# Trunk blocks: the previous block's final norm split over two projection steps, block 2's FFN tail run like blocks 0 and 1, and a shorter attention window

A Trainium2 kernel in Tile, reviewed for correctness before it was run.

## The reference

~~~python
import math
import jax, jax.numpy as jnp
from jax import lax
import numpy as np
D_MODEL = 1024
BATCH = 1
SEQ = 2048
DEPTH = 1
CHUNK = 64
MIX_WIDTH = D_MODEL
CONV_A_WIDTH = D_MODEL // 4
CONV_A_K = 3
CONV_B_WIDTH = D_MODEL // 4
CONV_B_K = 31
SB_HEAD_DIM = 64
SB_HEADS = (MIX_WIDTH - CONV_A_WIDTH - CONV_B_WIDTH) // SB_HEAD_DIM
SB_WIDTH = SB_HEADS * SB_HEAD_DIM
SB_BLOCK = 128
D_FF = 4 * D_MODEL
IN_COLS = 3 * CONV_A_WIDTH + 2 * CONV_B_WIDTH + 3 * SB_WIDTH
RMS_EPS = 1e-6
LN_EPS = 1e-5
kernel_name = "hymba_style_conv_stickbreaking_hybrid"
def _rmsnorm(x, g):
    xf = x.astype(jnp.float32)
    y = xf * lax.rsqrt(jnp.mean(xf * xf, axis=-1, keepdims=True) + RMS_EPS)
    return (y * g.astype(jnp.float32)).astype(x.dtype)
def _layernorm(x, g, b):
    xf = x.astype(jnp.float32)
    mu = jnp.mean(xf, axis=-1, keepdims=True)
    var = jnp.mean(jnp.square(xf - mu), axis=-1, keepdims=True)
    y = (xf - mu) * lax.rsqrt(var + LN_EPS)
    return (y * g.astype(jnp.float32) + b.astype(jnp.float32)).astype(x.dtype)
def _causal_dwconv(x, w):
    k, c = w.shape
    return lax.conv_general_dilated(
        x, w[:, None, :].astype(x.dtype),
        window_strides=(1,), padding=((k - 1, 0),),
        dimension_numbers=("NWC", "WIO", "NWC"),
        feature_group_count=c)
def _stick_breaking(q, k, v):
    t_len = q.shape[2]
    scale = 1.0 / math.sqrt(q.shape[-1])
    outs = []
    for q0 in range(0, t_len, SB_BLOCK):
        kv_len = q0 + SB_BLOCK
        qb = q[:, :, q0:kv_len]
        kb = k[:, :, :kv_len]
        vb = v[:, :, :kv_len]
        z = jnp.einsum("bhqd,bhkd->bhqk", qb, kb).astype(jnp.float32) * scale
        t_idx = q0 + jnp.arange(SB_BLOCK)[:, None]
        s_idx = jnp.arange(kv_len)[None, :]
        mask = s_idx < t_idx
        log_beta = jax.nn.log_sigmoid(z)
        log_1m = jnp.where(mask, log_beta - z, 0.0)
        suffix = lax.cumsum(log_1m, axis=3, reverse=True) - log_1m
        a = jnp.where(mask, jnp.exp(log_beta + suffix), 0.0)
        outs.append(jnp.einsum("bhqk,bhkd->bhqd", a.astype(v.dtype), vb))
    return jnp.concatenate(outs, axis=2)
def _layer(x, g_attn, w_in, w_conv_a, w_conv_b, b_conv_b, ln_b_g, ln_b_b, w_out,
           g_ffn, w_ff1, w_ff2):
    bsz, t_len, _ = x.shape
    h = _rmsnorm(x, g_attn)
    p = h @ w_in
    o0 = 0
    def take(n):
        nonlocal o0
        s = p[..., o0:o0 + n]
        o0 += n
        return s
    a_b = take(CONV_A_WIDTH)
    a_c = take(CONV_A_WIDTH)
    a_h = take(CONV_A_WIDTH)
    b_glu = take(2 * CONV_B_WIDTH)
    q = take(SB_WIDTH)
    k = take(SB_WIDTH)
    v = take(SB_WIDTH)
    y_a = a_b * _causal_dwconv(a_c * a_h, w_conv_a)
    g = b_glu[..., :CONV_B_WIDTH] * jax.nn.sigmoid(b_glu[..., CONV_B_WIDTH:])
    g = _causal_dwconv(g, w_conv_b) + b_conv_b
    y_b = jax.nn.silu(_layernorm(g, ln_b_g, ln_b_b))
    def heads(t):
        return t.reshape(bsz, t_len, SB_HEADS, SB_HEAD_DIM).transpose(0, 2, 1, 3)
    o = _stick_breaking(heads(q), heads(k), heads(v))
    y_c = o.transpose(0, 2, 1, 3).reshape(bsz, t_len, SB_WIDTH)
    x = x + jnp.concatenate([y_a, y_b, y_c], axis=-1) @ w_out
    h2 = _rmsnorm(x, g_ffn)
    x = x + jnp.square(jax.nn.relu(h2 @ w_ff1)) @ w_ff2
    return x
def setup_inputs(seed: int = 0) -> dict:
    key = jax.random.key(seed)
    ks = jax.random.split(key, 14)
    f32 = jnp.float32
    def nrm(k, shape, scale):
        return jax.random.normal(k, shape, f32) * scale
    return {
        "x": nrm(ks[0], (BATCH, SEQ, D_MODEL), 1.0),
        "g_attn": 1.0 + nrm(ks[1], (DEPTH, D_MODEL), 0.02),
        "w_in": nrm(ks[2], (DEPTH, D_MODEL, IN_COLS), D_MODEL ** -0.5),
        "w_conv_a": nrm(ks[3], (DEPTH, CONV_A_K, CONV_A_WIDTH), CONV_A_K ** -0.5),
        "w_conv_b": nrm(ks[4], (DEPTH, CONV_B_K, CONV_B_WIDTH), CONV_B_K ** -0.5),
        "b_conv_b": nrm(ks[5], (DEPTH, CONV_B_WIDTH), 0.02),
        "ln_b_g": 1.0 + nrm(ks[6], (DEPTH, CONV_B_WIDTH), 0.02),
        "ln_b_b": nrm(ks[7], (DEPTH, CONV_B_WIDTH), 0.02),
        "w_out": nrm(ks[8], (DEPTH, MIX_WIDTH, D_MODEL), MIX_WIDTH ** -0.5),
        "g_ffn": 1.0 + nrm(ks[9], (DEPTH, D_MODEL), 0.02),
        "w_ff1": nrm(ks[10], (DEPTH, D_MODEL, D_FF), D_MODEL ** -0.5),
        "w_ff2": nrm(ks[11], (DEPTH, D_FF, D_MODEL), D_FF ** -0.5),
        "g_final": 1.0 + nrm(ks[12], (D_MODEL,), 0.02),
    }
def reference(x, g_attn, w_in, w_conv_a, w_conv_b, b_conv_b, ln_b_g, ln_b_b, w_out,
              g_ffn, w_ff1, w_ff2, g_final):
    for l in range(DEPTH):
        x = _layer(x, g_attn[l], w_in[l], w_conv_a[l], w_conv_b[l], b_conv_b[l],
                   ln_b_g[l], ln_b_b[l], w_out[l], g_ffn[l], w_ff1[l], w_ff2[l])
    return _rmsnorm(x, g_final)
_drawn_inputs = setup_inputs
def setup_inputs(seed=0):
    import zlib
    import numpy as np
    out = dict(_drawn_inputs(seed))
    spreads = {}
    factors = {'g_attn': 2.87,
     'b_conv_b': 16.888,
     'ln_b_g': 64.0,
     'ln_b_b': 64.0,
     'g_ffn': 10.94,
     'g_final': 8.27}
    for name, (base, spread) in spreads.items():
        noise = np.random.default_rng([zlib.crc32(name.encode()), seed]).standard_normal(out[name].shape)
        drawn = base * np.exp(spread * noise) if base else spread * noise
        out[name] = __import__('jax').numpy.asarray(drawn.astype(out[name].dtype))
    for name, factor in factors.items():
        out[name] = (out[name] * factor).astype(out[name].dtype)
    return out
~~~

## The kernel before

This version passed the check below.

Parts that the change does not touch are left out, as marked.

~~~python
from contextlib import ExitStack
import concourse.bass as bass
import concourse.tile as tile
from concourse import mybir
from concourse.masks import make_identity
F32 = mybir.dt.float32
F32R = mybir.dt.float32r
I32 = mybir.dt.int32
AF = mybir.ActivationFunctionType
ALU = mybir.AluOpType
PSUM = bass.MemoryType.PSUM
DRAM = bass.MemoryType.DRAM
P = 128
S = 2048
D = 1024
DC = D // P
TB = 512
H = 8
HD = 64
FF = 4096
FC = FF // P
G = 4
HP = 200
LEFT = (0, 0, 0, 1, 0, 0, 0, 1)
RMS_EPS = 1e-6
LN_EPS = 1e-5
UNITS = ["G0", "G1", "A0", "A1", "A2", "K0", "K1", "Q0", "Q1", "V0", "V1"]
def f(ap):
    return ap.bitcast(F32)
class Side:
    def __init__(self, gen):
        self.gen, self.done, self.live = gen, 0.0, True
    def advance(self, upto):
        while self.live and self.done < upto:
            try:
                c = next(self.gen)
            except StopIteration:
                self.live = False
                return
            if c is None:
                return
            self.done += c
def weave(main, sides):
    done = 0.0
    sides = [(s, s.done, cost, t0, t1, last) for s, cost, t0, t1, last in sides]
# ... lines 46 to 51 left out
class Trunk:
# ... lines 53 to 67 left out
    def mm3(self, ps, items, start=True, stop=True):
        n = len(items)
        for k, (wh, wl, xh, xl) in enumerate(items):
            self.nc.tensor.matmul(ps, wh, xh, start=start and k == 0, stop=False)
        for wh, wl, xh, xl in items:
            self.nc.tensor.matmul(ps, wl, xh, start=False, stop=False)
        for k, (wh, wl, xh, xl) in enumerate(items):
            self.nc.tensor.matmul(ps, wh, xl, start=False, stop=stop and k == n - 1)
    def rsqrt(self, ss, scale, eps, cols=slice(0, 4)):
        nc, pool = self.nc, self.tiny
        y = pool.tile([P, 4], F32, name="rs_y", tag="rs_y", bufs=6)
        v = pool.tile([P, 4], F32, name="rs_v", tag="rs_v")[:, cols]
        hv = pool.tile([P, 4], F32, name="rs_h", tag="rs_h")[:, cols]
        t = pool.tile([P, 4], F32, name="rs_t", tag="rs_t")[:, cols]
# ... lines 82 to 85 left out
        else:
            nc.vector.scalar_tensor_tensor(v, ss[:, cols], scale, eps[:, cols], op0=ALU.mult, op1=ALU.add)
        nc.vector.tensor_scalar(hv, v, -0.5, None, op0=ALU.mult)
        nc.vector.tensor_scalar(yi, v.bitcast(I32), 1, None, op0=ALU.logical_shift_right)
        nc.vector.tensor_scalar(yi, yi, -1, 0x5F3759DF, op0=ALU.mult, op1=ALU.add)
        for _ in range(3):
# ... lines 92 to 107 left out
    def psum(self, name, tag):
        return self.ps.tile([P, TB], F32, name=name, tag=tag, bufs={"d": 4, "z": 2, "q": 1, "o": 1}[tag])
    def small(self, name, bufs=2):
        return self.tiny.tile([P, 4], F32, name=name, tag=name, bufs=bufs)
    def consts(self, ctx):
        nc, tc, a = self.nc, self.tc, self.a
        c = self.c = ctx.enter_context(tc.tile_pool(name="consts", bufs=1))
        self.tiny = ctx.enter_context(tc.tile_pool(name="tiny", bufs=2))
        self.ps = ctx.enter_context(tc.tile_pool(name="ps", bufs=1, space=PSUM))
        self.dr = ctx.enter_context(tc.tile_pool(name="dr", bufs=1, space=DRAM))
        self.gvec = {}
        t = c.tile([P, DC], F32, name="g_attn")
        nc.scalar.dma_start(t, a["g_attn"].rearrange("(d p) -> p d", p=P))
        self.gvec["g_attn"] = t
        self.gt = c.tile([P, 2, 30], F32, name="gt")
        self.ut = c.tile([P, 2, 2], F32, name="ut")
        nc.vector.memset(self.gt, 0.0)
        nc.vector.memset(self.ut, 0.0)
        self.ident = c.tile([P, P], F32, name="ident")
        make_identity(nc, self.ident)
        self.ones2 = c.tile([P, 2], F32, name="ones2")
        nc.vector.memset(self.ones2, 1.0)
        self.avg = c.tile([P, P], F32, name="avg")
        nc.vector.memset(self.avg, 1.0 / 256.0)
        self.KQ = self.dr.tile([H // 2, 2, P, 3, S], F32, name="KQ")
        self.VS = self.dr.tile([H, S, 2 * HD], F32, name="VS")
        self.Y = self.dr.tile([D, S], F32, name="Y")
        self.split_w = {n: self.dr.tile([k, 2, P, 2, DC // 2, P], F32, name="s_" + n) for n, k in (("w_out", DC), ("w1", FC))}
        self.split_w["w2"] = self.dr.tile([FC // G, DC // 2, P, 2, G, 2, P], F32, name="s_w2")
    def vectors(self):
        nc, tc, a, c = self.nc, self.tc, self.a, self.c
        for name in ("g_ffn", "g_final"):
            t = c.tile([P, DC], F32, name=name)
            self.dma(t, a[name].rearrange("(d p) -> p d", p=P))
            self.gvec[name] = t
        self.wa = c.tile([P, 2, 3], F32, name="wa")
        self.dma(self.wa, a["w_conv_a"].rearrange("(c p) k -> p c k", p=P))
        self.wb = c.tile([P, 2, 31], F32, name="wb")
        self.dma(self.wb, a["w_conv_b"].rearrange("(c p) k -> p c k", p=P))
        self.vb = {}
        for name in ("b_conv_b", "ln_b_g", "ln_b_b"):
            t = c.tile([P, 2], F32, name=name)
            self.dma(t, a[name].rearrange("(c p) -> p c", p=P))
            self.vb[name] = t
    def attention_consts(self, ctx):
        nc = self.nc
        c = ctx.enter_context(self.tc.tile_pool(name="aconsts", bufs=1))
        self.d1 = c.tile([P, 16, 33], F32, name="d1")
        nc.vector.memset(self.d1, 0.0)
        nc.vector.memset(self.d1[:, :, 32:33], 1.0)
    def p_pools(self, ctx):
        tc = self.tc
        self.wp = ctx.enter_context(tc.tile_pool(name="wp", bufs=1))
        self.xp = ctx.enter_context(tc.tile_pool(name="xp", bufs=1))
        self.st = ctx.enter_context(tc.tile_pool(name="st1", bufs=1))
        self.raw1 = ctx.enter_context(tc.tile_pool(name="raw1", bufs=1))
        self.mx = ctx.enter_context(tc.tile_pool(name="mx", bufs=1))
    def make_h(self, hf, tb, eng):
        nc = self.nc
        g = 2 * hf + tb
        ss = self.mx.tile([P, TB], F32, name="ss", tag="ss", bufs=2)
        for d in range(DC):
            t = self.rp.tile([P, TB], F32, name="xraw", tag="raw", bufs=self.rb)
            self.dma(t, self.a["xT"][d * P : (d + 1) * P, g * TB : (g + 1) * TB])
            gv = self.gvec["g_attn"][:, d : d + 1]
            hi = self.xp.tile([P, TB], F32R, name=f"xh{tb}_{d}", tag=f"xh{tb}", bufs=DC)
            lo = self.xp.tile([P, TB], F32R, name=f"xl{tb}_{d}", tag=f"xl{tb}", bufs=DC)
# ... lines 175 to 184 left out
    def norm_x(self, g):
        with self.tc.high_priority(offset=HP):
            self.norm_x_(g)
    def norm_x_(self, g):
# ... lines 189 to 191 left out
        R = self.mx.tile([P, TB], F32, name="R", tag="Rs", bufs=3)
        nc.scalar.activation(R, self.spread(y, tag), AF.Copy)
        self.R[g], self.rv[g] = R, y
    def w_load(self, n):
        for _ in self.w_steps(n):
            pass
    def w_steps(self, n):
        u = n % len(UNITS)
        lo = self.wp.tile([P, DC, 256], F32R, name=f"wl{n}", tag="wl", bufs=2)
        hi = self.wp.tile([P, DC, 256], F32R, name=f"wh{n}", tag="wh", bufs=2)
        for q in range(4):
            qs = slice(2 * q, 2 * q + 2)
            t = self.rp.tile([P, TB], F32, name="wraw", tag="raw", bufs=self.rb).rearrange("p (d c) -> p d c", d=2)
# ... lines 205 to 212 left out
    def p_start(self):
        nc = self.nc
        ws = [self.w_steps(0), self.w_steps(1)]
        for tb, units in ((0, (0, 1)), (1, (0,))):
            xs = self.make_h(0, tb, nc.vector)
            tiles = {(u, s): self.psum("ps_p", "dz"[tb]) for u in units for s in range(2)}
            for d in range(DC):
                next(xs)
                if tb == 0 and d % 2 == 0:
                    for w in ws:
                        next(w)
                for (u, sub), ps in tiles.items():
                    wh, wl, xh, xl = self.p_items(u, sub, tb, d)
                    nc.tensor.matmul(ps, wh, xh, start=d == 0, stop=False)
                    nc.tensor.matmul(ps, wl, xh, start=False, stop=False)
                    nc.tensor.matmul(ps, wh, xl, start=False, stop=d == DC - 1)
            for it in [xs] + ws:
                for _ in it:
                    pass
            if tb == 0:
                self.vectors()
# ... lines 234 to 236 left out
    def p_evac(self, hf, u, sub, tb, ps):
# ... lines 238 to 241 left out
        R = self.R[gtb]
        sig, ca = self.sig, self.ca
        if kind[0] == "G":
            c = u
            if sub == 0:
                t = mx.tile([P, TB], F32, name="sig", tag="sig", bufs=2)
# ... lines 248 to 251 left out
            else:
                g = mx.tile([P, 30 + TB], F32, name=f"g{c}_{gtb}", tag="g", bufs=4)
# ... lines 254 to 257 left out
        elif kind[0] == "A":
            c, role = divmod(2 * (u - 2) + sub, 3)
            if role == 0:
                t = mx.tile([P, TB], F32, name="ac", tag="sig", bufs=2)
# ... lines 262 to 264 left out
            elif role == 1:
                ub = mx.tile([P, 2 + TB], F32, name=f"u{c}_{gtb}", tag="u", bufs=2)
# ... lines 267 to 269 left out
                t = mx.tile([P, TB], F32, name="ca", tag="ca", bufs=2)
                nc.vector.tensor_scalar(t, ub[:, 0:TB], self.wa[:, c, 0:1], None, op0=ALU.mult)
                for k in (1, 2):
                    nc.vector.scalar_tensor_tensor(t, ub[:, k : k + TB], self.wa[:, c, k : k + 1], t, op0=ALU.mult, op1=ALU.add)
                nc.gpsimd.tensor_tensor(t, t, R, op=ALU.mult)
                ca[c, tb] = t
            else:
                y = self.st.tile([P, TB], F32, name="ya", tag="y", bufs=2)
                nc.vector.tensor_tensor(y, ps, ca[c, tb], op=ALU.mult)
                self.dma(self.Y[c * P : (c + 1) * P, ts], y)
        else:
            t = self.st.tile([P, TB], F32, name="kq", tag="y", bufs=2)
            nc.vector.tensor_tensor(t, ps, R, op=ALU.mult)
            hi = self.st.tile([P, TB], F32R, name="khi", tag="hi", bufs=self.sb)
            lo = self.st.tile([P, TB], F32R, name="klo", tag="lo", bufs=self.sb)
# ... lines 285 to 294 left out
    def p_v(self, hf, u, tb):
# ... lines 296 to 298 left out
        for b in range(4):
            ps = self.psum("ps_v", "d")[:, :256]
            bs = slice(b * P, (b + 1) * P)
            for d in range(DC):
                xh, xl = self.xh[tb][d][:, bs], self.xl[tb][d][:, bs]
                nc.tensor.matmul(ps, xh, hi[:, d, :], start=d == 0, stop=False)
                nc.tensor.matmul(ps, xh, lo[:, d, :], start=False, stop=False)
                nc.tensor.matmul(ps, xl, hi[:, d, :], start=False, stop=d == DC - 1)
            vt = self.st.tile([P, TB], F32R, name="vt", tag="hi", bufs=self.sb).rearrange("p (h a c) -> p h a c", h=4, a=2)
            pv = ps.rearrange("p (h c) -> p h c", h=4)
# ... lines 309 to 318 left out
    def p_half(self, hf):
# ... lines 320 to 324 left out
        for u, tb in order:
            n = hf * nu + u
            if (tb == 0 or (hf, u) == (0, 1)) and n + 1 < 2 * nu and n + 1 not in self.w:
                self.w_load(n + 1)
            if UNITS[u][0] == "V":
                yield from self.p_v(hf, u, tb)
            else:
                for sub in range(2):
                    ps = self.psum("ps_p", "d")
                    self.mm3(ps, [self.p_items(n, sub, tb, d) for d in range(DC)])
                    if 2 * hf + tb not in self.R:
                        self.norm_x(2 * hf + tb)
                    self.p_evac(hf, u, sub, tb, ps)
                    yield 5.2
            if hf == 0 and u == nu - 1:
                for _ in self.make_h(1, tb, self.nc.gpsimd):
                    pass
    def mixer_b(self, hf):
        nc = self.nc
        for tb in (2 * hf, 2 * hf + 1):
            acc = []
            for c in range(2):
                while (c, tb) not in self.g:
                    yield None
                g = self.g[c, tb]
                t = self.mx.tile([P, TB], F32, name=f"cb{c}", tag="cb", bufs=2)
                nc.vector.tensor_scalar(t, g[:, 0:TB], self.wb[:, c, 0:1], self.vb["b_conv_b"][:, c : c + 1], op0=ALU.mult, op1=ALU.add)
                for k in range(1, 31):
                    nc.vector.scalar_tensor_tensor(t, g[:, k : k + TB], self.wb[:, c, k : k + 1], t, op0=ALU.mult, op1=ALU.add)
                    if k % 3 == 0:
                        yield 1.8
                acc.append(t)
            mean = self.psum("ps_mean", "q")
            for c in range(2):
                nc.tensor.matmul(mean, self.avg, acc[c], start=c == 0, stop=c == 1)
            sqs = []
            for c in range(2):
                nc.vector.tensor_tensor(acc[c], acc[c], mean, op=ALU.subtract)
                sq = self.mx.tile([P, TB], F32, name="sq", tag="sq", bufs=2)
                nc.scalar.activation(sq, acc[c], AF.Square)
                sqs.append(sq)
            yield 1.8
# ... lines 367 to 369 left out
            R = self.spread(yv, "q")
            for c in range(2):
                gg, bb = self.vb["ln_b_g"][:, c : c + 1], self.vb["ln_b_b"][:, c : c + 1]
                nc.vector.tensor_tensor(acc[c], acc[c], R, op=ALU.mult)
                s = self.mx.tile([P, TB], F32, name="sq", tag="sq", bufs=2)
                nc.scalar.activation(s, acc[c], AF.Sigmoid, bias=bb, scale=gg)
                nc.scalar.activation(acc[c], acc[c], AF.Identity, bias=bb, scale=gg)
                y = self.st.tile([P, TB], F32, name="yb", tag="y", bufs=2)
                nc.gpsimd.tensor_tensor(y, acc[c], s, op=ALU.mult)
                self.dma(self.Y[256 + c * P : 256 + (c + 1) * P, tb * TB : (tb + 1) * TB], y)
                yield 1.8
# ... lines 381 to 383 left out
    def a_load(self, h, i):
        q0 = TB * i
        pool = self.at
        g = {"h": h, "i": i}
        t = pool.tile([P, 3, TB], F32R, name="KQd", tag="KQd", bufs=self.ab["KQd"])
# ... lines 389 to 392 left out
    def v_load(self, g):
        pool, i = self.at, g["i"]
        q0 = TB * i
        vs = self.VS[g["h"]]
        g["Vd0"] = pool.tile([P, 2, P], F32R, name="Vd0", tag="Vd0", bufs=1)
        self.load_r(g["Vd0"], vs[q0 : q0 + 256].rearrange("(p j) c -> p j c", j=2))
        g["Vd1"] = pool.tile([P, 4, P], F32R, name="Vd1", tag="Vl", bufs=self.ab["Vl"])
        self.load_r(g["Vd1"], vs[q0 : q0 + TB].rearrange("(p j) c -> p j c", j=4))
    def a_z(self, g, parts):
        nc = self.nc
        z = self.ps.tile([P, TB], F32, name="ps_z", tag="z", bufs=2)
        n = len(parts)
        for k, (keys, qc, oc) in enumerate(parts):
            nc.tensor.matmul(z[:, oc], keys, g["qh"][:, qc], start=k == 0, stop=False)
            nc.tensor.matmul(z[:, oc], keys, g["ql"][:, qc], start=False, stop=k == n - 1)
        return z
    def a_diag(self, z, n):
        nc, pool, ab = self.nc, self.at, self.ab
        t = pool.tile([P, TB], F32, name="A0", tag="A0", bufs=ab["A0"])
        om = pool.tile([P, TB], F32, name="om", tag="om", bufs=ab["om"])
# ... lines 413 to 421 left out
    def a_pass1(self, g):
        nc, pool, i = self.nc, self.at, g["i"]
        ab = self.ab
        lo, hi2 = slice(0, 256), slice(256, 512)
        def new(name, bufs, shape=(P, TB), dt=F32):
            return pool.tile(list(shape), dt, name=name, tag=name, bufs=bufs)
        if i:
            g["Kl"] = pool.tile([P, self.kmax], F32R, name="Kl", tag="Kl", bufs=self.ab["Kl"])
# ... lines 430 to 444 left out
        R = new("R", 2)
# ... lines 446 to 454 left out
        yield 1
        tot = self.a_cross_a(g, Rd, None)
        if not i:
            return
        J = 4 * i
        kl = g["Kl"][:, : TB * i].rearrange("c (p j) -> c p j", j=J)
        full = slice(0, TB)
        R = None
        for j in range(J - 1, -1, -1):
            z = self.a_z(g, [(kl[:, :, j], full, full)])
            t = new("A0", ab["A0"])
            if R is None:
                nc.scalar.activation(t, z, AF.Sigmoid, scale=0.125)
                R = new("R", 2)
                nc.scalar.activation(R, z, AF.Sigmoid, scale=-0.125)
            else:
# ... lines 471 to 475 left out
                R = Rn
# ... lines 477 to 479 left out
    def a_cross_a(self, g, R, seed):
        nc, pool = self.nc, self.at
        T = pool.tile([P, 16, 33], F32, name="T", tag="T", bufs=1)
        nc.gpsimd.memset(T[:, :, 32:33], 0.0)
        nc.vector.transpose(T[:, :, 0:32], R)
        O = pool.tile([P, 16, 33], F32, name="O", tag="O", bufs=1)
        fl = lambda x: x.rearrange("p a b -> p (a b)")[:, ::-1]
        nc.vector.tensor_tensor_scan(fl(O), fl(T), fl(self.d1), 1.0, op0=ALU.mult, op1=ALU.add)
        C = self.tiny.tile([P, 16], F32, name="C", tag="C", bufs=3)
        if seed is None:
            nc.gpsimd.memset(C[96:128], 1.0)
        else:
            nc.vector.tensor_copy(C[96:128], seed)
        for a in (2, 1, 0):
            s, d = slice(32 * a + 32, 32 * a + 64), slice(32 * a, 32 * a + 32)
            nc.vector.tensor_tensor(C[d], C[s], O[s, :, 0], op=ALU.mult)
        tot = None
        if seed is None:
            tot = self.tiny.tile([32, 16], F32, name="tot", tag="tot", bufs=2)
# ... lines 499 to 501 left out
        if seed is None:
            g["Qd"] = pool.tile([P, TB], F32, name="Qd", tag="Qd", bufs=self.ab["Qd"])
# ... lines 504 to 507 left out
    def a_pass2(self, g):
        nc, pool, i, h, ab = self.nc, self.at, g["i"], g["h"], self.ab
        self.v_load(g)
        o = self.ps.tile([P, TB], F32, name="ps_o", tag="o", bufs=1)
        if i:
            Ql = self.ps.tile([P, TB], F32, name="ps_q", tag="q", bufs=1)
            nc.vector.transpose(Ql, g["qt"])
        n = 3 + 4 * i
        Vl = None
        late = []
        for k in range(n):
            t = g["A0"][k]
            lo = pool.tile([P, TB], F32R, name="Alo", tag="Alo", bufs=self.ab["Alo"])
            hi = pool.tile([P, TB], F32R, name="Ahi", tag="Ahi", bufs=self.ab["Ahi"])
# ... lines 522 to 531 left out
            self.split(hi, lo, t, "pool")
            v = None
            if k >= 3:
                j = 4 * i - 1 - (k - 3)
                if j % 4 == 3:
                    Vl = pool.tile([P, 4, P], F32R, name="Vl", tag="Vl", bufs=ab["Vl"])
# ... lines 538 to 546 left out
        tmp = pool.tile([P, TB], F32, name="otmp", tag="om", bufs=ab["om"])[:HD]
        nc.scalar.activation(tmp, o[HD:P], AF.Copy)
        y = self.st.tile([P, TB], F32, name="yc", tag="y", bufs=self.ab["yc"])[:HD]
# ... lines 550 to 553 left out
    def a_av(self, g, o, n, k, v, hi, lo):
        nc = self.nc
        if k < 3:
            oc = slice(0, 256) if k == 0 else slice(256, 512)
            for b in range(2):
                v = g["Vd0"][:, 1 - b, :] if k == 0 else g["Vd1"][:, 5 - 2 * k - b, :]
                for x, xx in enumerate((hi, lo)):
                    nc.tensor.matmul(
                        o[:, oc],
                        v,
                        xx[:, 256 * b : 256 * b + 256],
                        start=k == 0 and b == 0 and x == 0,
                        stop=k == n - 1 and b == 1 and x == 1,
                    )
        else:
            nc.tensor.matmul(o, v, hi, start=False, stop=False)
            nc.tensor.matmul(o, v, lo, start=False, stop=k == n - 1)
    def attention(self, groups):
        prev = None
        nxt = self.a_load(*groups[0])
        for n in range(len(groups) + 1):
            g, nxt = nxt, None
            p1 = self.a_pass1(g) if g else iter(())
            p2 = self.a_pass2(prev) if prev else iter(())
            n1 = 3 + 4 * g["i"] if g else 0
            n2 = 3 + 4 * prev["i"] if prev else 0
            d1 = d2 = 0.0
            live1, live2 = g is not None, prev is not None
            loaded = False
            while live1 or live2:
                if live2 and (not live1 or d2 * max(n1, 1) <= d1 * max(n2, 1)):
                    try:
                        next(p2)
                        d2 += 1
                        yield 0.5
                    except StopIteration:
                        live2 = False
                elif live1:
                    try:
                        next(p1)
                        d1 += 1
                        yield 0.5
                    except StopIteration:
                        live1 = False
                if not loaded and self.ab["KQd"] > 1 and d1 >= n1 / 2 and n + 1 < len(groups):
                    nxt = self.a_load(*groups[n + 1])
                    loaded = True
            if not loaded and n + 1 < len(groups):
                nxt = self.a_load(*groups[n + 1])
            prev = g
    def piece(self, name, tb, t, parts, at):
        first = {"w_out": 0, "w1": 0, "w2": 1}[name]
        if tb <= first:
            for part, src in parts:
                raw = self.hp.tile([P, TB], F32, name="wraw", tag="xt", bufs=self.xb)
                self.dma(raw, src)
                self.split(part(t[:, 0]), part(t[:, 1]), raw)
        if tb == first:
            self.dma(self.split_w[name][at], t)
        elif tb > first:
            self.dma(t, self.split_w[name][at])
    def unit(self, name, c, tb, bufs):
        pieces = []
        for q in range(2):
            t = self.hp.tile([P, 2, DC // 2, P], F32R, name="w1", tag="w1", bufs=bufs)
            src = self.a[name][c][:, 4 * q : 4 * q + 4].rearrange("p d c -> p (d c)")
            self.piece(name, tb, t, [(lambda x: x.rearrange("p d c -> p (d c)"), src)], (c, q))
            pieces.append(t)
        return lambda d: (pieces[d // 4][:, 0, d % 4, :], pieces[d // 4][:, 1, d % 4, :])
    def w2_piece(self, g, q, tb, bufs):
        t = self.hp.tile([P, 2, G, 2, P], F32R, name="w2", tag="w2", bufs=bufs)
        parts = []
        for n in range(G // 2):
            part = lambda x, n=n: x[:, 2 * n : 2 * n + 2].rearrange("p u d c -> p (u d c)")
            parts.append((part, self.a["w2"][g, q, :, n]))
        self.piece("w2", tb, t, parts, (g, q))
        return t
    def square_sum(self, ss, t, d):
        nc = self.nc
        if d == 0:
            nc.scalar.activation(ss, t, AF.Square)
        else:
            sq = self.hp.tile([P, TB], F32, name="sq", tag="ot", bufs=self.ob)[:, : t.shape[1]]
            nc.scalar.activation(sq, t, AF.Square)
            nc.vector.tensor_tensor(ss, ss, sq, op=ALU.add)
    def y_order(self, tb):
        return (0, 1, 6, 7, 2, 3, 4, 5) if tb == 3 else (0, 1, 6, 2, 3, 4, 5, 7)
    def y_load(self, tb, ms):
        ts = slice(tb * TB, (tb + 1) * TB)
        for m in ms:
            t = self.hp.tile([P, TB], F32, name="yraw", tag="xt", bufs=self.xb)
            self.dma(t, self.Y[m * P : (m + 1) * P, ts])
            self.yraw[tb, m] = t
    def block(self, tb, before):
        nc, a, hp = self.nc, self.a, self.hp
        w1b, w2b = 4, 3
        ts = slice(tb * TB, (tb + 1) * TB)
        w1, w2, nw2 = {}, {}, [0]
        def need1(c):
            if c < FC and c not in w1:
                w1[c] = self.unit("w1", c, tb, w1b)
        def need_out(c):
            if c < DC and c not in wu:
                wu[c] = self.unit("w_out", c, tb, w1b)
        def need2(n):
            for k in range(nw2[0], min(n + 1, FC + 4 * (tb == 3))):
                w2[k] = self.w2_piece(min(k // 4, FC // G - 1), k % 4, tb, w2b)
                nw2[0] = k + 1
        hh, hl, acc = [None] * DC, [None] * DC, [None] * DC
        yh, yl = [None] * DC, [None] * DC
        wu = {}
        for k, m in enumerate(self.y_order(tb)):
            if (tb, m) not in self.yraw:
                self.y_load(tb, [m])
            if k == 0:
                need_out(0)
            if m >= 6:
                yh[m], yl[m] = (hp.tile([P, TB], F32R, name="y" + e, tag="f" + e, bufs=G + 1) for e in "hl")
            elif m % 2 == 0:
                y2 = hp.tile([P, 2, G, 2, P], F32R, name="y2", tag="w2", bufs=w2b).rearrange("p a (m u) d c -> p a m (u d c)", m=2)
                for k in range(2):
                    yh[m + k], yl[m + k] = y2[:, 0, k], y2[:, 1, k]
            self.split(yh[m], yl[m], self.yraw[tb, m])
        ss = hp.tile([P, TB], F32, name="ss", tag="ss", bufs=2)
        xts, pss = {}, {}
        def x2(d):
            t = self.ha.tile([P, TB], F32, name=f"acc{d}", tag=f"acc{d}", bufs=1)
            nc.vector.tensor_tensor(t, pss[d], xts[d], op=ALU.add)
            acc[d] = t
            gv = self.gvec["g_ffn"][:, d : d + 1]
            hh[d] = self.ha.tile([P, TB], F32R, name="hh", tag="hh", bufs=DC)
            hl[d] = self.ha.tile([P, TB], F32R, name="hl", tag="hl", bufs=DC)
            nc.scalar.activation(hh[d], t, AF.Copy, scale=gv)
            nc.vector.scalar_tensor_tensor(hl[d], t, gv, f(hh[d]), op0=ALU.mult, op1=ALU.subtract)
            self.square_sum(ss, t, d)
        for d in range(DC):
            xts[d] = hp.tile([P, TB], F32, name="xt", tag="xt", bufs=self.xb)
            self.dma(xts[d], a["xT"][d * P : (d + 1) * P, ts])
            need_out(d + 1)
            w = wu.pop(d)
            pss[d] = self.psum("ps_x2", "d")
            self.mm3(pss[d], [(*w(m), yh[m], yl[m]) for m in self.y_order(tb)])
            if d == 1:
                before()
                x2(0)
            if d > 0:
                x2(d)
            yield 5.2
        need1(0)
        fh, fl = {}, {}
        def ffn1(c):
            need1(c + 1)
            w = w1.pop(c)
            ps = self.psum("ps_u", "d")
            for q in range(2):
                self.mm3(ps, [(*w(d), hh[d], hl[d]) for d in range(4 * q, 4 * q + 4)], start=q == 0, stop=q == 1)
            nc.scalar.activation(ps, ps, AF.Relu)
            nc.scalar.activation(ps, ps, AF.Square)
            if tb >= 2 and c > FC - G:
                hi = self.at.tile([P, TB], F32R, name="fh", tag="Ahi", bufs=self.ab["Ahi"])
                lo = self.at.tile([P, TB], F32R, name="fl", tag="Alo", bufs=self.ab["Alo"])
            else:
                hi = hp.tile([P, TB], F32R, name="fh", tag="fh", bufs=G + 1)
                lo = hp.tile([P, TB], F32R, name="fl", tag="fl", bufs=G + 1)
            nc.scalar.activation(hi, ps, AF.Copy)
            nc.vector.tensor_tensor(lo, ps, f(hi), op=ALU.subtract)
            fh[c], fl[c] = hi, lo
            yield 5.2
        def ffn2(g, cols=slice(0, TB), ahead=0, again=0):
            cs = range(g * G, (g + 1) * G)
            def items(d):
                n = 4 * (g + again) + d // 2
                need2(n)
                t = w2[n]
                return [(t[:, 0, c % G, d % 2], t[:, 1, c % G, d % 2], fh[c][:, cols], fl[c][:, cols]) for c in cs]
            begun = []
            for d in range(ahead):
                begun.append(self.psum("ps_y", "d")[:, cols])
                self.mm3(begun[d], items(d)[:-1], stop=False)
            for d in range(DC):
                if d < ahead:
                    ps = begun[d]
                    self.mm3(ps, items(d)[-1:], start=False)
                else:
                    ps = self.psum("ps_y", "d")[:, cols]
                    self.mm3(ps, items(d))
                nc.vector.tensor_tensor(acc[d][:, cols], acc[d][:, cols], ps, op=ALU.add)
                if g == FC // G - 1:
                    self.square_sum(ss2[:, cols], acc[d][:, cols], d)
                yield 0.65 * G
                if d % 2:
                    need2(4 * (g + again) + d // 2 + w2b)
        yield from ffn1(0)
        need2(0)
        mt = self.small("mt")
        nc.vector.tensor_scalar(mt, self.colsum([ss], "d"), 1.0 / D, RMS_EPS, op0=ALU.mult, op1=ALU.add)
        em = self.small("em")
        nc.vector.scalar_tensor_tensor(em, mt, RMS_EPS, mt, op0=ALU.mult, op1=ALU.mult)
        ms = hp.tile([P, TB], F32, name="ms", tag="ss", bufs=2)
        nc.scalar.activation(ms, self.spread(mt, "d"), AF.Copy)
        for d in range(DC):
            nc.vector.tensor_tensor(acc[d], acc[d], ms, op=ALU.mult)
        ss2 = hp.tile([P, TB], F32, name="ss2", tag="ss", bufs=2)
        for c in range(1, FC):
            yield from ffn1(c)
            if c < w2b:
                need2(c)
            if c % G == 0 and not (tb >= 2 and c == FC - G):
                yield from ffn2(c // G - 1)
        if tb >= 2:
            yield from ffn2(FC // G - 2)
        if tb < 3:
            self.attend(tb + 1)
            self.y_load(tb + 1, self.y_order(tb + 1)[: self.xb])
            yield from ffn2(FC // G - 1, ahead=2)
            self.end = lambda: self.finish(tb, acc, ss2, em)
        else:
            left, right = slice(0, TB // 2), slice(TB // 2, TB)
            yield from ffn2(FC // G - 1, left)
            fin = self.finish_(tb, acc, ss2, em, left)
            with self.tc.high_priority(offset=HP):
                for n, _ in enumerate(ffn2(FC // G - 1, right, again=1)):
                    for _ in range(LEFT[n]):
                        next(fin, None)
            self.end = lambda: (self.finish(tb, acc, ss2, em, right), list(fin))
    def finish(self, *args):
        with self.tc.high_priority(offset=HP):
            for _ in self.finish_(*args):
                pass
    def finish_(self, tb, acc, ss2, em, cols=slice(0, TB)):
        nc, a, hp = self.nc, self.a, self.hp
        ts = slice(tb * TB + cols.start, tb * TB + cols.stop)
        bs = range(cols.start // P, cols.stop // P)
        b = slice(bs[0], bs[-1] + 1)
        y = self.rsqrt(self.colsum([ss2], "d", bs), 1.0 / D, em, b)
        yield
        R = self.spread(y, "d", bs)
        yield
        for d in range(DC):
            t = acc[d] if tb == 3 else hp.tile([P, TB], F32, name="ot", tag="ot", bufs=self.ob)
            t = t[:, cols]
            nc.vector.scalar_tensor_tensor(t, acc[d][:, cols], self.gvec["g_final"][:, d : d + 1], R[:, cols], op0=ALU.mult, op1=ALU.mult)
            (nc.scalar if tb == 3 and d % 2 else nc.sync).dma_start(a["out"][d * P : (d + 1) * P, ts], t)
            yield
    def build(self):
        tc = self.tc
        with ExitStack() as ctx:
            self.consts(ctx)
            self.attention_consts(ctx)
            self.g, self.u, self.w, self.R, self.rv, self.sig, self.ca, self.ss, self.yraw = ({} for _ in range(9))
            with ExitStack() as c1:
                self.p_pools(c1)
                self.w_eng = "dve"
                self.sb = 2
                self.xl = [[None] * DC for _ in range(2)]
                self.xh = [[None] * DC for _ in range(2)]
                with tc.tile_pool(name="raw0", bufs=1) as self.rp:
                    self.rb = 21
                    self.p_start()
                self.rp = self.raw1
                self.rb = 5
                self.at = c1.enter_context(tc.tile_pool(name="at1", bufs=1))
                self.ab = dict(KQd=1, Kl=1, A0=5, om=2, Qd=1, Alo=2, Ahi=2, Vl=1, late=1, yc=2)
                weave(self.p_half(0), [(Side(self.mixer_b(0)), 83, 20, 225, True)])
                self.heads = {}
                a0 = Side(self.attention([(h, 0) for h in range(H)]))
                weave(self.p_half(1), [(Side(self.mixer_b(1)), 90, 0, 200, True), (a0, 28, 0, 220, True)])
            with ExitStack() as c2:
                self.at = c2.enter_context(tc.tile_pool(name="at2", bufs=1))
                self.st = c2.enter_context(tc.tile_pool(name="st2", bufs=1))
                self.ha = c2.enter_context(tc.tile_pool(name="ha", bufs=1))
                self.hp = c2.enter_context(tc.tile_pool(name="hp", bufs=1))
                self.xb = 5
                self.ob = 2
                self.kmax = 1536
                self.ab = dict(KQd=1, Kl=1, A0=15, om=2, Qd=1, Alo=3, Ahi=3, Vl=2, late=2, yc=1)
                at = Side(self.attention([(h, i) for i in (1, 2, 3) for h in range(H)]))
                self.heads = {}
                def attend(i):
                    while self.heads.get(i, 0) < H:
                        at.advance(at.done + 1)
                self.attend = attend
                self.end = lambda: None
                for tb in range(4):
                    weave(self.block(tb, self.end), [(at, (92, 85, 99)[tb], 45, 365 if tb < 2 else 345, False)] if tb < 3 else [])
                self.end()
_VECS = ["g_attn", "w_conv_a", "w_conv_b", "b_conv_b", "ln_b_g", "ln_b_b", "g_ffn", "g_final"]
def kernel(**inputs):
    import numpy as np
    import concourse.bacc as _bacc
    from concourse.bass_utils import run_bass_kernel_spmd as _run
    def lay(x):
        return np.ascontiguousarray(x)
    x = np.asarray(inputs["x"])
    w_in = np.asarray(inputs["w_in"])[0]
    cols = []
    for c in (0, 128):
        cols += [np.arange(1024 + c, 1152 + c), np.arange(768 + c, 896 + c)]
    for c in (0, 128):
        cols += [np.arange(256 + c, 384 + c), np.arange(512 + c, 640 + c), np.arange(c, 128 + c)]
    cols += [np.arange(1792, 2304), np.arange(1280, 1792), np.arange(2304, 2816)]
    w_in = w_in[:, np.concatenate(cols)]
    arrays = {
        "xT": lay(x[0].T),
        "w_in": lay(w_in.reshape(DC, P, len(UNITS), 256).transpose(2, 1, 0, 3)),
        "w_out": lay(np.asarray(inputs["w_out"])[0].reshape(DC, P, DC, P).transpose(2, 1, 0, 3)),
        "w1": lay(np.asarray(inputs["w_ff1"])[0].reshape(DC, P, FC, P).transpose(2, 1, 0, 3)),
        "w2": lay(np.asarray(inputs["w_ff2"])[0].reshape(FC // G, G // 2, 2, P, DC // 2, 2, P).transpose(0, 4, 3, 1, 2, 5, 6)).reshape(
            FC // G, DC // 2, P, G // 2, TB
        ),
        "g_attn": lay(np.asarray(inputs["g_attn"])[0]),
        "w_conv_a": lay(np.asarray(inputs["w_conv_a"])[0].T),
        "w_conv_b": lay(np.asarray(inputs["w_conv_b"])[0].T),
        "b_conv_b": lay(np.asarray(inputs["b_conv_b"])[0]),
        "ln_b_g": lay(np.asarray(inputs["ln_b_g"])[0]),
        "ln_b_b": lay(np.asarray(inputs["ln_b_b"])[0]),
        "g_ffn": lay(np.asarray(inputs["g_ffn"])[0]),
        "g_final": lay(np.asarray(inputs["g_final"])),
    }
    nc = _bacc.Bacc("TRN2", target_bir_lowering=False, num_devices=1)
    a = {}
    for name, v in arrays.items():
        a[name] = nc.dram_tensor(f"in_{name}", v.shape, F32, kind="ExternalInput").ap()
    a["out"] = nc.dram_tensor("outT", (D, S), F32, kind="ExternalOutput").ap()
    with tile.TileContext(nc, schedule_with_timeline_sim=True) as tc:
        Trunk(tc, a).build()
    r = _run(nc, [{f"in_{k}": v for k, v in arrays.items()}], core_ids=[0])
    return lay(r.results[0]["outT"].T).reshape(1, S, D)
~~~

## The change

The previous block's final normalisation used to run in one piece after the second output-projection matmul group, so the tensor engine waited on the rsqrt chain. The finish is now a generator: column sums and rsqrt are issued after projection group 1, and the broadcast and output writes after group 2, so group 2's matmuls cover the vector work. Block 2 now uses the same FFN buffers and order as blocks 0 and 1, and attention is paced to end slightly earlier, at 320. The last block finishes itself inside its own generator.

~~~diff
--- before.py
+++ after.py
@@ -692,12 +692,18 @@
             need_out(d + 1)
             w = wu.pop(d)
             pss[d] = self.psum("ps_x2", "d")
             self.mm3(pss[d], [(*w(m), yh[m], yl[m]) for m in self.y_order(tb)])
-            if d == 1:
-                before()
+            with self.tc.high_priority(offset=HP):
+                if d == 1:
+                    next(before, None)
+                elif d == 2:
+                    for _ in before:
+                        pass
+            if d == 2:
                 x2(0)
-            if d > 0:
+                x2(1)
+            if d > 1:
                 x2(d)
             yield 5.2
         need1(0)
         fh, fl = {}, {}
@@ -708,9 +714,9 @@
             for q in range(2):
                 self.mm3(ps, [(*w(d), hh[d], hl[d]) for d in range(4 * q, 4 * q + 4)], start=q == 0, stop=q == 1)
             nc.scalar.activation(ps, ps, AF.Relu)
             nc.scalar.activation(ps, ps, AF.Square)
-            if tb >= 2 and c > FC - G:
+            if tb == 3 and c > FC - G:
                 hi = self.at.tile([P, TB], F32R, name="fh", tag="Ahi", bufs=self.ab["Ahi"])
                 lo = self.at.tile([P, TB], F32R, name="fl", tag="Alo", bufs=self.ab["Alo"])
             else:
                 hi = hp.tile([P, TB], F32R, name="fh", tag="fh", bufs=G + 1)
@@ -757,26 +763,28 @@
         for c in range(1, FC):
             yield from ffn1(c)
             if c < w2b:
                 need2(c)
-            if c % G == 0 and not (tb >= 2 and c == FC - G):
+            if c % G == 0 and not (tb == 3 and c == FC - G):
                 yield from ffn2(c // G - 1)
-        if tb >= 2:
+        if tb == 3:
             yield from ffn2(FC // G - 2)
         if tb < 3:
             self.attend(tb + 1)
             self.y_load(tb + 1, self.y_order(tb + 1)[: self.xb])
             yield from ffn2(FC // G - 1, ahead=2)
-            self.end = lambda: self.finish(tb, acc, ss2, em)
+            self.end = self.finish_(tb, acc, ss2, em)
         else:
             left, right = slice(0, TB // 2), slice(TB // 2, TB)
             yield from ffn2(FC // G - 1, left)
             fin = self.finish_(tb, acc, ss2, em, left)
             with self.tc.high_priority(offset=HP):
                 for n, _ in enumerate(ffn2(FC // G - 1, right, again=1)):
                     for _ in range(LEFT[n]):
                         next(fin, None)
-            self.end = lambda: (self.finish(tb, acc, ss2, em, right), list(fin))
+            self.finish(tb, acc, ss2, em, right)
+            for _ in fin:
+                pass
     def finish(self, *args):
         with self.tc.high_priority(offset=HP):
             for _ in self.finish_(*args):
                 pass
@@ -832,12 +840,11 @@
                 def attend(i):
                     while self.heads.get(i, 0) < H:
                         at.advance(at.done + 1)
                 self.attend = attend
-                self.end = lambda: None
+                self.end = iter(())
                 for tb in range(4):
-                    weave(self.block(tb, self.end), [(at, (92, 85, 99)[tb], 45, 365 if tb < 2 else 345, False)] if tb < 3 else [])
-                self.end()
+                    weave(self.block(tb, self.end), [(at, (92, 85, 99)[tb], 45, 365 if tb < 2 else 320, False)] if tb < 3 else [])
 _VECS = ["g_attn", "w_conv_a", "w_conv_b", "b_conv_b", "ln_b_g", "ln_b_b", "g_ffn", "g_final"]
 def kernel(**inputs):
     import numpy as np
     import concourse.bacc as _bacc
~~~

## The check

The check is the build for the chip, then a run in the instruction-level simulator with its race detector on. The run must end, and the outputs must be finite and agree with the reference within bounds. The ways it can end:

A. it passes
B. a data race: two accesses to the same memory (SBUF, PSUM or DRAM) that nothing orders, a PSUM bank conflict among them
C. a semaphore race: a wait that different increments can meet, or an increment or clear that is not ordered with a wait and can change what the wait sees
D. deadlock or hang: instructions wait on each other for ever, whether the build finds the cycle, the simulator stops, or the run times out
E. NaN or inf turns up in an output or on the way
F. wrong values: finite, but they differ from the reference by more than the check allows
G. a read of memory that was never written or still holds another tile's data, or an access out of bounds
H. the build refuses the kernel: no space, an operand or instruction that the hardware rules do not allow, or a check of the builder such as low-precision accumulation
I. the chip stops the program with an error

## The review, before the run

**PSUM tag "d" (4 banks): least trusted place.** `if d == 2: x2(0); x2(1)` postpones the evacuation of `pss[0]` and `pss[1]`. First writes now run `pss[0]`, `pss[1]`, colsum, `pss[2]`, spread, `pss[3]`.
- When spread needs a bank, three are held by `pss[0..2]`. They cannot be released first, because `x2(0)` writes `acc0` (`bufs=1`). That slot waits for the old `acc0` to be read by the finish, which needs spread.
- The fourth bank is colsum's. Its reader is the rsqrt, traced in full by `next(before, None)` at d == 1. That chain needs `ss2`, `em` and tiny tiles only, so the bank returns without help from `pss` or `acc`.
- Slots come from a free pool, so spread takes that bank. Strict rotation would hand it `pss[0]`'s bank and close a cycle.
- `pss[3]` is first written after spread in code order, so it cannot take colsum's bank. Demand peaks at exactly 4.
- Attention uses "z", "q" and "o", so it takes no "d" bank between the yields.

**Generator handling.** `self.end = self.finish_(tb, acc, ss2, em)` binds the old block's own list and tiles, and `block(tb, self.end)` receives it before the next block rebinds anything. The first `next` stops after rsqrt; the d == 2 loop drains spread and eight outputs. Block 0 gets `iter(())`, safe for both uses. No block yield lies inside the `high_priority` context. `x2` runs for 0, 1, 2 at d == 2 and then 3 to 7, so each runs once and d == 0 still initialises `ss`.

**SBUF slots.**
- "xt", 5 slots: up to three `xts` are live instead of two. In block 0 the weight raws for `need_out` are transient and two slots remain. `x2(0)` there waits on no finish.
- "ss", 2 slots: old `ss2` plus new `ss`; `ms` of the old block is long released.
- "ot", 2 slots: the finish's eight tiles come before the squares of `x2(1)` onward, as before. Each is freed by its output DMA.
- "w1", 4 slots: two units of two pieces, unchanged.
- `rs_y` has 6 buffers, and one is held across a projection step. `em` has 2 and is read before the new block writes its own.

**Block 2's tail.** `tb == 3 and c > FC - G` puts `fh[29..31]` back in the hp tag with 5 slots. At c == 28 five are live, and `ffn2(6)` then frees four, as in blocks 0 and 1. The two conditions around `ffn2` change together, so group 6 runs exactly once for every block.

For block 3's Y, `fh[28..31]` plus y6 fill five slots and y7 waits for block 2's last `ffn2`. That `ffn2` takes nothing from "xt", because w2 raws exist only for tb <= 1. Its w2 pieces precede the `y2` tiles in their tag. There is no cycle.

**Attention window.** 345 to 320 changes only pacing. `self.attend(tb + 1)` still traces every head before `y_load`, so Y's DRAM writes precede its reads. Block 3's use of "Ahi"/"Alo" still takes three slots after attention has ended.

**Block 3's end.** `self.finish(..., right)` and the drain of `fin` keep their old order and priority, with the pools still open. The left spread, right colsum and right spread use at most three banks.

**Ordering, races, numerics.** All new sequences use Tile tiles, so semaphores and bank ordering are generated from the accesses. No arithmetic, shape, start/stop flag or pool size changed. Outputs still read `acc` before `x2` reuses its slot. Each `scalar_tensor_tensor` has at most one PSUM input.

The remaining doubt is the zero-margin bank count, in case an unshown line in colsum or spread takes a second bank.

Chances: A 89%, B 1%, C 0.5%, D 6%, E 0.5%, F 1%, G 1%, H 0.5%, I 0.5%.

Forecast: A

## The result

The version passed the check. It also gave the right result on a Trainium2 chip.

## An earlier try

An earlier version of this change deadlocked:

~~~text
DeadlockException: Deadlock detected!
Tile xt_10924 (needed by I-10925, InstDMACopy from kernel.py::60) is waiting for a slot of tag 'xt' (without tag= or offset=, a tile's tag is its name) of pool 'hp' (bufs=5); all of that tag's slots are held by xt_10675, xt_10706, xt_10775, xt_10815, xt_10884.
Tile acc0_10759 (needed by I-10760, InstTensorTensor from kernel.py::681) is waiting for a slot of tag 'acc0' (without tag= or offset=, a tile's tag is its name) of pool 'ha' (bufs=1); all of that tag's slots are held by acc0_5529.
Tile acc1_10766 (needed by I-10767, InstTensorTensor from kernel.py::681) is waiting for a slot of tag 'acc1' (without tag= or offset=, a tile's tag is its name) of pool 'ha' (bufs=1); all of that tag's slots are held by acc1_5536.
Tile ps_R_10846 (needed by I-10847, InstMatmult from kernel.py::106) is waiting for a slot of tag 'd' of pool 'ps' (bufs=4); all of that tag's slots are held by ps_x2_10681, ps_x2_10712, ps_x2_10781, ps_x2_10821.
[cut]
~~~

From that version to this one:

~~~diff
--- before.py
+++ after.py
@@ -690,24 +690,25 @@
             xts[d] = hp.tile([P, TB], F32, name="xt", tag="xt", bufs=self.xb)
             self.dma(xts[d], a["xT"][d * P : (d + 1) * P, ts])
             need_out(d + 1)
             w = wu.pop(d)
             pss[d] = self.psum("ps_x2", "d")
             self.mm3(pss[d], [(*w(m), yh[m], yl[m]) for m in self.y_order(tb)])
             with self.tc.high_priority(offset=HP):
                 if d == 1:
                     next(before, None)
-                elif d == 3:
+                elif d == 2:
                     for _ in before:
                         pass
-            if d == 1:
+            if d == 2:
                 x2(0)
-            if d > 0:
+                x2(1)
+            if d > 1:
                 x2(d)
             yield 5.2
         need1(0)
         fh, fl = {}, {}
         def ffn1(c):
             need1(c + 1)
             w = w1.pop(c)
             ps = self.psum("ps_u", "d")
             for q in range(2):
~~~

## Which parts matter

Each of these was run through the same check:

- the change without its part at lines 712 to 712 (from `if tb >= 2 and c > FC - G:`) of the kernel before: passed the check
- the change without its part at lines 761 to 763 (from `if c % G == 0 and not (tb >= 2 and c == FC - G):`) of the kernel before: passed the check

## Why

**PSUM tag "d", 4 banks: the riskiest place.** The previous block's finish needs one bank for colsum and later one for spread. The new block's `pss[d]` take banks from the same tag.

Bank `pss[0]` is freed only by `x2(0)`. That writes `acc0`, which has one slot, still held by the previous block's `acc0` until the finish has read it. That read needs `R`, which is spread's bank. So spread must find a bank that no `pss` holds.

In this version the first writes run `pss[0]`, `pss[1]`, colsum, `pss[2]`, spread, `pss[3]`. Three banks are held by `pss[0..2]`. The fourth is colsum's, and `next(before, None)` issues its reader, the whole rsqrt, before the generator's first `yield`. The bank comes back without help from `acc` or `pss`. `pss[3]` follows spread in code order, so it cannot take that bank first. The margin is zero.

**The earlier try shows the slip.** It drained `before` at `elif d == 3:` and issued `x2(0)` and `x2(1)` at d == 1. Code order was then `pss[0]`, `pss[1]`, colsum, `x2(0)`, `x2(1)`, `pss[2]`, `x2(2)`, `pss[3]`, spread.

The message agrees. `acc0_10759` falls between `ps_x2_10712` and `ps_x2_10781`, and `ps_R_10846` comes after `ps_x2_10821`, so the four holders are `pss[0]` to `pss[3]`. They fill all four banks, so one of them holds the bank colsum had given back. `ps_R_10846`, behind these four in code order, waits for a bank. The first holder needs `acc0_10759`, which waits for `acc0_5529`. That older tile's remaining reader, the finish's output, needs `ps_R_10846`. High priority did not help, because tiles of one tag are first written in code order. The `xt` wait is a consequence: the five holders are the `xts` of five trips whose `x2` cannot run.

**Tag "ot", 2 slots: why deferring `x2` also matters.** `square_sum` takes an "ot" tile for every d except 0, and the finish's outputs take eight. With `x2(1)` traced before the drain, its square precedes the finish's tiles in that tag. The square needs the new `acc1`, whose slot waits for a finish output that must itself come later in "ot". That would be a second cycle, whatever the bank count. Issuing `x2(0)` and `x2(1)` after the drain puts all eight finish tiles first. The printed part of the message has no "ot" line, and moving the drain alone was not run.

**Values.** `finish_` is bound to the old block's `acc`, `ss2` and `em` by `self.end = self.finish_(tb, acc, ss2, em)`. Each `x2(d)` still runs once, with d == 0 first, so `ss` is initialised.

**Block 2's tail.** Both conditions around `ffn2` moved to `tb == 3`, so group 6 runs once. The runs with either part left out passed, so neither by itself is needed to pass the check. With the old order and the new slots, `fh[24..28]` fill the five slots before `ffn2(6)` in code order. The hi tiles of c = 29 to 31 must wait, holding three `ps_u` banks. One "d" bank is left for `ffn2(6)`, which frees the slots. That count fits the pass.

**Not settled.** The 320 window and block 3's inline finish have no run of their own. They and the tail edits were already in the deadlocked version, so the loop edit alone separates failure from pass. Which half of it was necessary rests on counting.

## On a chip

This version also gave the right result on a Trainium2 chip, for the inputs that were run. The Trainium skill's PSUM page says that two engines in the same bank and quadrant at the same time make the chip raise an error, without arbitration; the check counts such a conflict under B, and it found none here.

## The review in hindsight

The forecast was right. The deciding step was writing out the first writes, "`pss[0]`, `pss[1]`, colsum, `pss[2]`, spread, `pss[3]`", and then showing that colsum's bank "returns without help from `pss` or `acc`". Together with the remark that `pss[3]` comes after spread and cannot take that bank, this is the count that separates the passing version from the earlier deadlock, where `pss[3]` came before spread.

The line on "ot" was also important: "the finish's eight tiles come before the squares of `x2(1)` onward". It rules out a second cycle, which by the code the earlier order contained. The review states it as a fact and does not say what would happen otherwise.

On block 2's tail the review treats the freeing of four slots by `ffn2(6)` as the safeguard. The run that kept the old order passed as well, so `ffn2(6)` did not have to come before c = 29 to 31 in code order; by the count above it is still what frees the slots there.

The doubt it kept, the zero-margin bank count, was the right place for it.

## What to carry to other kernels

When work of a previous iteration is spread out among the next iteration's steps, list the first writes of every shared tag in code order and count the holders at each point where the old work needs a slot. A holder whose release depends on that same old work must not be able to fill the last slot: here three accumulators before spread passed and four deadlocked. Raising priority did not repair such an order in the earlier try, which also traced the finish at high priority.
